# A change to a kernel

A Trainium2 kernel in Tile. Each change is traced through the code before it is run; then its result is given, and at the end why.

## The inputs

From the reference program:

~~~python
D_MODEL = 1024
BATCH = 1
SEQ = 512
DEPTH = 2
GRID_W = 64
CTX_LEN = 256
N_MIXERS = 4
EPS = 1e-6
F32 = jnp.float32
ML_HEADS = 4
ML_DK = 256
ML_DV = 512
ML_QK = ML_HEADS * ML_DK
ML_INNER = ML_HEADS * ML_DV
ML_CHUNK = 64
ML_SPLITS = (ML_QK, 2 * ML_QK, 2 * ML_QK + ML_INNER, 2 * ML_QK + 2 * ML_INNER, 2 * ML_QK + 3 * ML_INNER)
ML_PROJ = 2 * ML_QK + 3 * ML_INNER + 4 * ML_HEADS
AT_HEADS = 16
AT_KV_HEADS = 4
AT_GROUP = AT_HEADS // AT_KV_HEADS
AT_HEAD_DIM = 64
AT_WINDOW = 128
AT_BLOCK = 128
AT_Q = AT_HEADS * AT_HEAD_DIM
AT_KV = AT_KV_HEADS * AT_HEAD_DIM
AT_SPLITS = (AT_Q, AT_Q + AT_KV, AT_Q + 2 * AT_KV)
AT_PROJ = 2 * AT_Q + 2 * AT_KV
ROPE_BASE = 10000.0
SC_WIDTH = D_MODEL
SC_KSIZE = 3
SC_PROJ = 4 * SC_WIDTH
HG_EXPAND = 128
HG_HEADS = D_MODEL // HG_EXPAND
HG_FDIM = HG_HEADS * HG_EXPAND
HG_IDIM = D_MODEL
HG_HEAD_I = HG_IDIM // HG_HEADS
HG_CHUNK = 64
HG_SPLITS = (HG_FDIM, 2 * HG_FDIM, 3 * HG_FDIM, 3 * HG_FDIM + HG_IDIM)
def setup_inputs(seed: int = 0) -> dict:
    key = jax.random.key(seed)
    ks = iter(jax.random.split(key, 40))
    def nrm(shape, scale):
        return scale * jax.random.normal(next(ks), shape, F32)
    n_a, n_b, n_c, n_d = (_layers_of(m) for m in range(N_MIXERS))
    d = D_MODEL
    f_bias = jnp.linspace(3.0, 6.0, ML_HEADS, dtype=F32)
    ml_gate_b = jnp.stack([nrm((n_a, ML_HEADS), 0.1), f_bias + nrm((n_a, ML_HEADS), 0.1),
                           nrm((n_a, ML_HEADS), 0.1), f_bias + nrm((n_a, ML_HEADS), 0.1)], axis=1)
    return {
        'x': nrm((BATCH, SEQ, d), 1.0),
        'c': nrm((BATCH, d), 1.0),
        'ctx': nrm((BATCH, CTX_LEN, d), 1.0),
        'c_ctx': nrm((d,), 1.0),
        'ada_w': nrm((DEPTH, d, 3 * d), 0.5 * d ** -0.5),
        'ada_b': nrm((DEPTH, 3 * d), 0.02),
        'norm_g': 1.0 + nrm((DEPTH, d), 0.02),
        'ml_w_in': nrm((n_a, d, ML_PROJ), d ** -0.5),
        'ml_gate_b': ml_gate_b,
        'ml_head_g': 1.0 + nrm((n_a, ML_INNER), 0.02),
        'ml_w_out': nrm((n_a, ML_INNER, d), ML_INNER ** -0.5),
        'at_w_in': nrm((n_b, d, AT_PROJ), d ** -0.5),
        'at_q_g': 1.0 + nrm((n_b, AT_HEAD_DIM), 0.02),
        'at_k_g': 1.0 + nrm((n_b, AT_HEAD_DIM), 0.02),
        'at_sink': nrm((n_b, AT_HEADS), 1.0),
        'at_w_out': nrm((n_b, AT_Q, d), AT_Q ** -0.5),
        'sc_w_in': nrm((n_c, d, SC_PROJ), d ** -0.5),
        'sc_conv_w': nrm((n_c, SC_KSIZE, SC_WIDTH), SC_KSIZE ** -0.5),
        'sc_conv_b': nrm((n_c, SC_WIDTH), 0.02),
        'sc_w_out': nrm((n_c, SC_WIDTH, d), SC_WIDTH ** -0.5),
        'hg_w_in': nrm((n_d, d, HG_PROJ), d ** -0.5),
        'hg_f_b': nrm((n_d, 2, HG_FDIM), 0.1),
        'hg_lb': nrm((n_d, 2, DEPTH, HG_FDIM), 0.1),
        'hg_head_g': 1.0 + nrm((n_d, HG_IDIM), 0.02),
        'hg_w_out': nrm((n_d, HG_IDIM, d), HG_IDIM ** -0.5),
    }
def setup_inputs(seed=0):
    import zlib
    import numpy as np
    out = dict(_drawn_inputs(seed))
    spreads = {}
    factors = {'ada_b': 3.611,
     'norm_g': 8.0,
     'ml_head_g': 8.0,
     'at_q_g': 8.0,
     'at_k_g': 8.0,
     'at_sink': 8.0}
    for name, (base, spread) in spreads.items():
        noise = np.random.default_rng([zlib.crc32(name.encode()), seed]).standard_normal(out[name].shape)
        drawn = base * np.exp(spread * noise) if base else spread * noise
        out[name] = __import__('jax').numpy.asarray(drawn.astype(out[name].dtype))
    for name, factor in factors.items():
        out[name] = (out[name] * factor).astype(out[name].dtype)
    return out
~~~

## The kernel

This version passes the check below. Parts that the changes do not touch are left out, as marked.

~~~python
from contextlib import ExitStack
import concourse.bass as bass
import concourse.tile as tile
from concourse import mybir
from concourse.masks import make_identity
from concourse._compat import with_exitstack
F32 = mybir.dt.float32
F32R = mybir.dt.float32r
BF16 = mybir.dt.bfloat16
I32 = mybir.dt.int32
AF = mybir.ActivationFunctionType
ALU = mybir.AluOpType
AX = mybir.AxisListType
P = 128
D = 1024
KT = D // P
TL = 512
TC = 256
T = TL + TC
EPS = 1e-6
NH0 = 4
MAGIC = 196608.0
CLAMP = 30.0
NEG = -30000.0
BIG = -(2.0**100)
ACTN = 1
RS0 = 1.34 * 2.0**62
PASSES = ((0, 0), (0, 1), (1, 0))
@with_exitstack
def hybrid_kernel(ctx: ExitStack, tc: tile.TileContext, a: dict, out: bass.AP, dbg=None):
    nc = tc.nc
    ve, se, ge, te, sy = nc.vector, nc.scalar, nc.gpsimd, nc.tensor, nc.sync
    dbg = dbg or {}
    sb = ctx.enter_context(tc.tile_pool(name="sb", bufs=1))
    dr = ctx.enter_context(tc.tile_pool(name="dr", bufs=1, space=bass.MemoryType.DRAM))
    sb0 = tc.alloc_tile_pool(name="sb0", bufs=1, reuse_waits="tile")
    ps0 = tc.alloc_tile_pool(name="ps0", bufs=1, space=bass.MemoryType.PSUM, reuse_waits="tile")
    cnt = [0]
    def mk(pool, shape, dt, tag, bufs=1, name=None):
        cnt[0] += 1
        return pool.tile(shape, dt, tag=tag, bufs=bufs, name=f"{name or tag}{cnt[0]}")
    def t_(shape, dt, tag, bufs=1):
        return mk(sb, shape, dt, tag, bufs)
    def t0(shape, dt, tag, bufs=1):
        return mk(sb0, shape, dt, tag, bufs)
    def big(name):
        return mk(ps0, [P, 1024], F32, "big", 3, name)
    def ch(name):
        return mk(ps0, [P, 1024], F32, "ch", 1, name)
    def tmp(n=T, dt=F32):
        return t0([P, n], dt, "tmp", 5)
    def f32(ap):
        return ap.bitcast(F32)
    def copy(eng, dst, src):
        if eng is se:
            se.copy(dst, src)
        else:
            eng.tensor_copy(dst, src)
    def split(src, hi, lo, he=None, le=None):
        copy(he or se, hi, src)
        return (le or ve).tensor_sub(lo, src, f32(hi))
    def tri(dst, src, d, nb):
        sgn = 1 - 2 * d
        ge.affine_select(out=dst, in_=src, pattern=[[0, nb], [sgn, P]], compare_op=ALU.is_ge,
                         fill=NEG, base=0, channel_multiplier=-sgn)
    vga, vgb = t0([P, 3072], F32, "vga"), t0([P, 3072], F32, "vgb")
# ... lines 67 to 73 left out
    def ada0(i):
        st = stage[i % 11]
        sy.dma_start(st, a["ada"][0, i // 2, :, 1 - i % 2])
        return st
    adab = t_([P, 2, 3, KT], F32, "adab")
    sy.dma_start(adab, a["adab"])
    ng = t_([P, 2, KT], F32, "ng")
    sy.dma_start(ng, a["ng"])
    st0 = [ada0(i) for i in range(2)]
    def load_x():
        xs = [t_([P, 4, T], F32, n) for n in ("xa", "xb")]
        for j in range(KT):
            sy.dma_start(xs[j // 4][:, j % 4], a["xin"][:, j])
        return xs, [xs[j // 4][:, j % 4] for j in range(KT)]
    _, x = load_x()
    hg = t_([P, 16], F32, "hg")
    sy.dma_start(hg, a["hg"])
    gb = t_([P, 1], F32, "gb")
    sy.dma_start(gb, a["gb"])
    ones = t0([P, P], F32, "ones")
    ge.memset(ones, 1.0)
    zero = tmp()[:, 0:P]
    ge.memset(zero, 0.0)
    onesr = t_([P, P], F32R, "onesr")
    ve.tensor_copy(onesr, ones)
    zeror = t0([P, P], F32R, "zeror")
    ve.tensor_copy(zeror, zero)
    sel = []
    for d in range(2):
# ... lines 103 to 105 left out
        sel.append(s)
    ident = t_([P, P], F32, "ident")
    make_identity(nc, ident)
    rowt = t0([P, T], F32, "rowt")
    ge.memset(rowt, 1.0)
    modc = t_([P, 2, 3, KT, 2], F32, "modc")
    bp1 = t_([P, 2, KT], F32, "bp1")
    ve.tensor_scalar(bp1, adab[:, :, 1], 1.0, None, op0=ALU.add)
    def load_w(src, le=None, he=None, raw=None):
        if raw is None:
            raw = t_([P, 1024], F32, "wraw", 2)
        sy.dma_start(raw, src)
        hi = t_([P, 1024], F32R, "whi", 3)
        lo = t_([P, 1024], F32R, "wlo", 3)
        split(raw, hi, lo, he, le)
        return [w.rearrange("p (k c) -> p k c", k=4) for w in (hi, lo)]
    def load_unit(arr, le=None):
        return [load_w(arr[hf], le) for hf in range(2)]
    def after(*insts):
        st = ExitStack()
        for i in insts:
            st.enter_context(tc.issue_after(getattr(i, "ins", i)))
        return st
    def mm3(outs, w, ms, first, last):
        for i, (s, m) in enumerate(PASSES):
            for o, mv in zip(outs, ms):
                te.matmul(o, w[s], mv[m], start=first and i == 0, stop=last and i == 2)
    def rsqrt(dst, v, y, w, prev=None):
        if prev is not None:
            with after(prev):
                tbl = se.preload_act_table_set("natural_log_exp_and_others")
            with after(tbl):
                se.activation(y, v, AF.Ln)
        else:
            se.activation(y, v, AF.Ln)
        exp = se.activation(y, y, AF.Exp, scale=-0.5)
        ve.tensor_mul(w, y, y)
        ve.scalar_tensor_tensor(w, w, -0.5, v, ALU.mult, ALU.mult)
        return exp, ve.scalar_tensor_tensor(dst, w, 1.5, y, ALU.add, ALU.mult)
    def dots(layer, part, j, src, c2, vecs=(0, 1), pool=()):
        for v in vecs:
            if v in pool:
                ge.tensor_mul(src, src, c2[:, v])
                se.activation(src, src, AF.Copy, accum_out=modc[:, layer, part, j, v : v + 1])
                continue
            junk = t0([P, 1024], BF16, "junk", 1)
            ve.tensor_tensor_reduce(
                out=junk, in0=src, in1=c2[:, v], scale=1.0, scalar=0.0,
                op0=ALU.mult, op1=ALU.add, accum_out=modc[:, layer, part, j, v : v + 1])
    def mod_fix(layer, part, j, nv=2):
        m = modc[:, layer, part, j, 0:nv]
        if part == 1:
            ve.tensor_scalar(m, m, bp1[:, layer, j : j + 1], ng[:, layer, j : j + 1], op0=ALU.add, op1=ALU.mult)
        else:
            ve.tensor_scalar(m, m, adab[:, layer, part, j : j + 1], None, op0=ALU.add)
    HL = HC = None
    def hparts(k, lat=True, cx=True):
        r = []
        if lat:
            r.append((HL[:, 0, k], HL[:, 1, k]))
        if cx:
            r.append((HC[:, 0, k], HC[:, 1, k]))
        return r
    for v in range(2):
# ... lines 170 to 174 left out
    for js in parts:
        sq = tmp()
        lastsq = se.activation(sq, x[js[0]], AF.Square)
        if len(js) > 1:
            sq1 = tmp()
            se.activation(sq1, x[js[1]], AF.Square)
            lastadd = ge.tensor_add(sq, sq, sq1)
        for l, r in ((0, TL), (TL, T)):
            laststat = te.matmul(pst[:, l:r], ones, sq[:, l:r], start=(js == (0, 1)), stop=(js == (7,)))
    rstd = t0([P, T], F32, "bc0")
    v_ = tmp()
    ve.tensor_scalar(v_, pst[:, 0:T], 1.0 / D, EPS, op0=ALU.mult, op1=ALU.add)
    rstd_exp, rstd_done = rsqrt(rstd, v_, tmp(), tmp(), lastsq)
    HL = t_([P, 2, KT, TL], F32R, "HL")
    HC = t_([P, 2, KT, TC], F32R, "HC")
    wgt = t0([P, 2048], F32R, "s")
    wg = [wgt[:, i * 1024 : (i + 1) * 1024].rearrange("p (k c) -> p k c", k=KT) for i in range(2)]
    raw = t_([P, 1024], F32, "wraw", 2)
    sy.dma_start(raw, a["wg"])
    with after(lastsq, lastadd):
        split(raw, wgt[:, 0:1024], wgt[:, 1024:2048], se, ge)
    acc = [big("pqk") for _ in range(3)]
    pg = ch("pgate")
    for u in range(2):
        with after(laststat):
            te.matmul(acc[2][:, u * TL : (u + 1) * TL], zeror, wgt[:, 0:TL], start=True, stop=False)
    wq = [[None, None], [None, None]]
    for j in range(KT):
        if j % 4 == 0:
            for u in range(2):
                with after(lastsq if u == j == 0 else rstd_exp, lastadd, *([rstd_done] if j else [])):
                    wq[u][j // 4] = load_w(a["w0"][0, u, j // 4], None if j else ge,
                                           raw=t0([P, 1024], F32, "pb") if u and not j else None)
        for i in (2 * j, 2 * j + 1):
            with after(*([xr0] if j else [])):
# ... lines 210 to 214 left out
        for v, (l, r) in enumerate(((0, TL), (TL, T))):
            se.activation(hf[:, l:r], xr[:, l:r], AF.Identity,
                          scale=modc[:, 0, 1, j, v : v + 1], bias=modc[:, 0, 0, j, v : v + 1])
        split(hf[:, 0:TL], HL[:, 0, j], HL[:, 1, j], se, ge if j else ve)
        split(hf[:, TL:T], HC[:, 0, j], HC[:, 1, j], se, ge)
        st, sp = j == 0, j == KT - 1
        mm3((pg[:, 0:TL], pg[:, TL:T]), (wg[0][:, j], wg[1][:, j]), hparts(j), st, sp)
        for u in range(2):
            w = wq[u][j // 4]
            for f in range(2):
                c = slice(f * P, (f + 1) * P)
                mm3([acc[u][:, f * TL : (f + 1) * TL]], (w[0][:, j % 4, c], w[1][:, j % 4, c]), hparts(j, cx=False), st, sp)
                for i, (wi, m) in enumerate(PASSES):
                    te.matmul(acc[2][:, u * TL + f * TC : u * TL + (f + 1) * TC], w[wi][:, j % 4, c], HC[:, m, j],
                              start=False, stop=sp and f == 1 and i == 2)
    qkp = t0([P, 6144], F32R, "qkp")
    qk = qkp.rearrange("p (m f t) -> p m f t", m=4, f=2)
    for u in range(2):
        for f in range(2):
            split(acc[2][:, u * TL + f * TC : u * TL + (f + 1) * TC], qk[:, 2 * u, f, TL:T], qk[:, 2 * u + 1, f, TL:T])
    for f in range(2):
        for u in range(2):
            evac = split(acc[u][:, f * TL : (f + 1) * TL], qk[:, 2 * u, f, 0:TL], qk[:, 2 * u + 1, f, 0:TL])
    negM_d = dr.tile([64, T], F32, name="negM_d")
    mexp_d = dr.tile([64, T], F32, name="mexp_d")
    gcol = t0([P, 6, 8], F32, "gcol")
    ebcol = t0([P, 6, 8], F32, "ebcol")
    def gates(pg):
# ... lines 243 to 247 left out
        ve.tensor_scalar(t2, f, CLAMP, 0.0, op0=ALU.add, op1=ALU.min)
# ... lines 249 to 252 left out
        ve.tensor_scalar(t2, f, MAGIC, MAGIC, op0=ALU.add, op1=ALU.subtract)
        ve.tensor_sub(f, f, t2)
        def scan(dst, src, op):
            for r, (c0, l0) in ((slice(0, 32), (slice(TL, T), slice(0, TL))),
                                (slice(32, 64), (slice(T - 1, TL - 1, -1), slice(TL - 1, None, -1)))):
                ve.tensor_tensor_scan(dst[r, c0], src[r, c0], src[r, c0], 0.0, op0=op, op1=ALU.bypass)
                last = dst[r, T - 1 : T] if r.start == 0 else dst[r, TL : TL + 1]
                ve.tensor_tensor_scan(dst[r, l0], src[r, l0], src[r, l0], last, op0=op, op1=ALU.bypass)
        scan(t3, t2, ALU.add)
        scan(t2, f, ALU.add)
        fa, fb = t3, t2
        ve.tensor_scalar(f, i_, MAGIC, MAGIC, op0=ALU.add, op1=ALU.subtract)
# ... lines 265 to 274 left out
        sy.dma_start(mexp_d, fa)
        for src, dst in ((f, gcol), (i_, ebcol)):
            pt = ch("pgt")
            for b in range(6):
                te.transpose(pt[:, b * 64 : (b + 1) * 64], src[:, b * P : (b + 1) * P], ident[0:64, 0:64])
            p3 = pt[:, 0:384].rearrange("p (b c) -> p b c", b=6)
            for d in range(2):
                gates.last = ve.tensor_copy(dst[:, :, 4 * d : 4 * d + 4], p3[:, :, 32 * d : 32 * d + 4])
    def proj_ft(unit, f, name):
        pb = big(name)
        for k in range(KT):
            hi, lo = unit[k // 4]
            c = slice(f * P, (f + 1) * P)
            mm3((pb[:, 0:TL], pb[:, TL:T]), (hi[:, k % 4, c], lo[:, k % 4, c]), hparts(k), k == 0, k == KT - 1)
        return pb
    def q_k(h):
        qkp = t0([P, 6144], F32R, "qkp")
        v = qkp.rearrange("p (m f t) -> p m f t", m=4, f=2)
        for u in range(2):
            unit = load_unit(a["w0"][h, u])
            for f in range(2):
                pb = proj_ft(unit, f, "pqk")
                split(pb[:, 0:T], v[:, 2 * u, f], v[:, 2 * u + 1, f])
        return qkp, v
    def scores(v):
        s = t0([P, 3584], F32, "s")
        for b in (4, 5, 0, 1, 2, 3):
            pb = big("psc")
            ks = slice(b * P, (b + 1) * P)
            for f in range(2):
                w = (v[:, 2, f, ks], v[:, 3, f, ks])
                lat, cx = [[(v[:, 0, f, l:r], v[:, 1, f, l:r])] for l, r in ((0, TL), (TL, T))]
                if b < 4:
                    mm3((pb[:, 0:TL],), w, lat, f == 0, f == 1)
                else:
                    mm3((pb[:, 0:TL], pb[:, TL:T]), w, lat + cx, f == 0, f == 1)
            o, n = (b * TL, TL) if b < 4 else (2048 + (b - 4) * T, T)
            scores.last = se.mul(s[:, o : o + n], pb[:, 0:n], 0.0625)
        return s
    def decay(h, s, qkp):
# ... lines 315 to 318 left out
        def col(t, b, d):
            return t[:, b, 4 * d + h : 4 * d + h + 1]
        def rows(d):
            nM[d] = t0([P, T], F32, f"bc{d}")
            sy.dma_start(nM[d], negM_d[32 * d + h : 32 * d + h + 1].partition_broadcast(P))
            sy.dma_start(rowt[32 * d : 32 * d + 1], mexp_d[32 * d + h : 32 * d + h + 1])
            nD[d] = tmp()
            tri(nD[d].rearrange("p (b t) -> p b t", t=P), nM[d].rearrange("p (b t) -> p b t", t=P), d, 6)
        def ebl(d, b, *ranges):
            e = tmp()
            l, r = b * P, (b + 1) * P
            se.activation(e[:, l:r], nD[d][:, l:r], AF.Exp, bias=col(gcol, b, d))
            for lo, hi in ranges:
                se.activation(e[:, lo:hi], nM[d][:, lo:hi], AF.Exp, bias=col(gcol, b, d))
            return e
        def mul(dst, e, d, b, s_ap):
            ve.scalar_tensor_tensor(dst, e, col(ebcol, b, d), s_ap, ALU.mult, ALU.mult)
        n = 0
        def den_split(acc):
            hl = [tmp(T, F32R), tmp(T, F32R)]
            split(acc, hl[0], hl[1])
            return hl
        def den_mm(d, hl):
            nonlocal n
            for i in range(2):
                for lo, hi in ((0, TL), (TL, T)):
                    te.matmul(pd[:, lo:hi], sel[d], hl[i][:, lo:hi], start=(n == 0), stop=(n == 3))
                n += 1
# ... lines 347 to 366 left out
        hl = den_split(acc)
        yield
        pd = ch("pden")
        den_mm(1, hl)
# ... lines 371 to 386 left out
        hl = den_split(acc)
        yield
        den_mm(0, hl)
        den = tmp()[0:64]
# ... lines 391 to 419 left out
        for b in (4, 5, 0, 1, 2, 3):
# ... lines 421 to 423 left out
            pl[b] = (hi, lo)
        yield pl
    def v_proj(h, vv):
        for u in range(2):
            unit = load_unit(a["w0"][h, 2 + u], ge)
            for tp in range(3):
                pb = big("pv")
                pbv = pb.rearrange("p (b c) -> p b c", b=2)
                for b in range(2):
                    n = 2 * tp + b
                    for k in range(KT):
                        hk = [(HL[:, m, k, n * P : (n + 1) * P] if n < 4 else HC[:, m, k, (n - 4) * P : (n - 3) * P])
                              for m in range(2)]
                        w = unit[k // 4]
                        mm3((pbv[:, b, 0:256],), hk, [(w[0][:, k % 4], w[1][:, k % 4])], k == 0, k == KT - 1)
                split(pbv[:, :, 0:256], *[m[:, 2 * tp : 2 * tp + 2, u * 256 : (u + 1) * 256] for m in vv])
                yield
    def pv(vv, pl, s):
        H = s[:, 0 : 4 * T].rearrange("p (e t) -> p e t", e=4)
        ss = tmp()
        for e in range(4):
            pb = big("ppv")
            ec = slice(e * P, (e + 1) * P)
            for n, b in enumerate((4, 5, 0, 1, 2, 3)):
                hi, lo = pl[b]
# ... lines 449 to 453 left out
            if e == 0:
                se.activation(ss, pb[:, 0:T], AF.Square)
            else:
                sq = tmp()
                lastsq = se.activation(sq, pb[:, 0:T], AF.Square)
                ge.tensor_add(ss, ss, sq)
        hl = [tmp(T, F32R), tmp(T, F32R)]
        split(ss, hl[0], hl[1])
        pb = ch("pss")
        for i in range(2):
# ... lines 464 to 466 left out
        ve.tensor_scalar(v, pb[:, 0:T], 1.0 / 512, EPS, op0=ALU.mult, op1=ALU.add)
        r = t0([P, T], F32, "bc0")
        rsqrt(r, v, tmp(), tmp(), lastsq)
        for e in range(4):
            (ge if e % 2 else ve).tensor_mul(H[:, e], H[:, e], r)
        return H
    def o_z(h, finish, pre=None):
# ... lines 474 to 476 left out
        else:
            xb = t_([P, 4, T], F32, "xb")
            so_t = [xb[:, 0], xb[:, 1]]
        for half in range(2):
            uo = load_unit(a["w0"][h, 4 + 2 * half])
            so = []
            for f in range(2):
                pb = proj_ft(uo, f, "po")
                t = so_t[f]
                se.activation(t, pb[:, 0:T], AF.Tanh, scale=0.5)
                so.append(t)
                if pre:
                    pre(2 * half + f, t)
            yield
            uz = load_unit(a["w0"][h, 5 + 2 * half])
            for f in range(2):
# ... lines 493 to 495 left out
                for l, r in [(TL, T), (0, TL)] if h == 3 and e == 3 else [(0, T)]:
                    se.activation(t[:, l:r], pb[:, l:r], AF.Tanh, scale=0.5)
                    ve.scalar_tensor_tensor(t[:, l:r], t[:, l:r], 1.0, pb[:, l:r], ALU.add, ALU.mult)
                    finish(e, t, so[f], l, r)
            yield
    def w_out(h, g, parts, done=None, ws=None):
        for u in range(4):
            hi, lo = ws[u] if ws else load_w(a["wo0"][h, u], ge)
            for f in range(2):
                dt = 2 * u + f
                pb = big("pwo")
                c = slice(f * P, (f + 1) * P)
                for e in range(4):
                    mm3([pb[:, l:r] for _, l, r in parts], (hi[:, e, c], lo[:, e, c]),
                        [(g[0][:, e, l:r], g[1][:, e, l:r]) for _, l, r in parts], e == 0, e == 3)
                for v, l, r in parts:
                    ve.scalar_tensor_tensor(x[dt][:, l:r], pb[:, l:r], modc[:, 0, 2, dt, v : v + 1], x[dt][:, l:r],
                                            ALU.mult, ALU.add)
                if done:
                    done(dt)
            yield
    LAT, CTX = (0, 0, TL), (1, TL, T)
    def run(gen):
        for _ in gen:
            pass
    gates(pg)
    s = scores(qk)
    ve.tensor_scalar(hg, hg, 0.25, None, op0=ALU.mult)
    todo = [(0, 2, j, 2) for j in range(KT)] + [(1, p, j, 2 if p < 2 else 1) for p in range(3) for j in range(KT)]
    stage = [vga[:, 2048:3072], t0([P, 1024], F32, "qkt")]
    def mods(n):
        for _ in range(min(n, len(todo))):
            layer, part, j, nv = todo.pop(0)
            st = stage[len(todo) % 2]
            sy.dma_start(st, a["ada"][layer, j, :, part])
            dots(layer, part, j, st, c2, range(nv), pool=(1,) if len(todo) > 18 else ())
            mod_fix(layer, part, j, nv)
    xa = t_([P, 4, T], F32, "xa")
    def keep(e, t, so, l, r):
        ve.scalar_tensor_tensor(xa[:, e], so, 1.0, t, ALU.add, ALU.mult)
    dec = decay(0, s, qkp)
    oz = o_z(0, keep)
    next(dec)
    next(oz)
    with after(gates.last, scores.last):
        mods(4)
    next(oz)
    next(dec)
    mods(6)
    next(oz)
    next(oz)
    pl = next(dec)
    stage[1] = t0([P, 1024], F32, "pb")
    mods(4)
    vgb = t0([P, 3072], F32R, "vgb")
    vv = [t_([P, 6, 512], F32R, "xb"), vgb.rearrange("p (t e) -> p t e", t=6)]
    for _ in v_proj(0, vv):
        mods(3)
    mods(len(todo))
    H = pv(vv, pl, s)
    g = [m.rearrange("p (e t) -> p e t", e=4) for m in (t0([P, 3072], F32R, "vga"), vgb)]
    for e in range(4):
        t = tmp()
        ve.scalar_tensor_tensor(t, xa[:, e], hg[:, e : e + 1], H[:, e], ALU.mult, ALU.mult)
        split(t, g[0][:, e], g[1][:, e])
    xs, x = load_x()
    for h in range(1, NH0):
        qkp, qk = q_k(h)
        wo = w_out(h - 1, g, (LAT, CTX))
        next(wo)
        s = scores(qk)
        dec = decay(h, s, qkp)
        next(dec)
        next(wo)
        next(wo)
        next(dec)
        next(wo)
        vgs = [t0([P, 3072], F32R, n) for n in ("vga", "vgb")]
        vv = [m.rearrange("p (t e) -> p t e", t=6) for m in vgs]
        vp = v_proj(h, vv)
        next(vp)
        pl = next(dec)
        run(vp)
        H = pv(vv, pl, s)
        g = [m.rearrange("p (e t) -> p e t", e=4) for m in vgs]
        def pre(e, so, H=H):
            ve.scalar_tensor_tensor(so, so, 1.0, H[:, e], ALU.add, ALU.mult)
        def gated(e, t, so, l, r, g=g, h=h):
            t = t[:, l:r]
            ve.scalar_tensor_tensor(t, t, hg[:, 4 * h + e : 4 * h + e + 1], so[:, l:r], ALU.mult, ALU.mult)
            split(t, g[0][:, e, l:r], g[1][:, e, l:r])
        run(o_z(h, gated, pre))
    def sums(part, ss):
        _, l, r = part
        def done(dt):
            if dt == 0:
                se.activation(ss, x[0][:, l:r], AF.Square)
            else:
                sq = tmp()[:, 0 : r - l]
                done.last = se.activation(sq, x[dt][:, l:r], AF.Square)
                ve.tensor_add(ss, ss, sq)
        return done
    def norm1(part, ss, h1, prev):
        v, l, r = part
        n = r - l
        pb = ch("pstat")[:, 0:n]
        te.matmul(pb, ones, ss, start=True, stop=True)
        w = tmp()[:, 0:n]
        ve.tensor_scalar(w, pb, 1.0 / D, EPS, op0=ALU.mult, op1=ALU.add)
        rsqrt(ss, w, tmp()[:, 0:n], tmp()[:, 0:n], prev)
        for j in range(KT):
            xr, hf = tmp()[:, 0:n], tmp()[:, 0:n]
            (ge if j % 3 else ve).tensor_mul(xr, x[j][:, l:r], ss)
            ve.tensor_scalar(hf, xr, modc[:, 1, 1, j, v : v + 1], modc[:, 1, 0, j, v : v + 1], op0=ALU.mult, op1=ALU.add)
            split(hf, h1[:, 0, j], h1[:, 1, j])
    ssc, ssl = t0([P, TC], F32, "bc0"), t0([P, TL], F32, "bc1")
    w3a, w3s = t0([P, 6, 4, 256], F32R, "qkp"), t0([P, 3584], F32R, "s")
    w3b = w3s[:, 0:2048].rearrange("p (m k c) -> p m k c", m=2, k=4)
    ws = []
    for u in range(4):
        hi, lo = (w3a[:, 2 * u], w3a[:, 2 * u + 1]) if u < 3 else (w3b[:, 0], w3b[:, 1])
        raw = t_([P, 1024], F32, "wraw", 2)
        sy.dma_start(raw, a["wo0"][3, u])
        split(raw.rearrange("p (k c) -> p k c", k=4), hi, lo)
        ws.append((hi, lo))
    kunit = load_unit(a["w1"][0])
    vunit = [load_w(a["w1"][1, 0])]
    pbt = t0([P, 1792], F32R, "pb")
    raw = t_([P, 1024], F32, "wraw", 2)
    sy.dma_start(raw, a["w1"][1, 1])
    vh = [pbt[:, 0:1024], w3s[:, 2048:3072]]
    split(raw, *vh)
    vunit.append([m.rearrange("p (k c) -> p k c", k=4) for m in vh])
    sums_c, sums_l = sums(CTX, ssc), sums(LAT, ssl)
    run(w_out(3, g, (CTX,), sums_c, ws))
    HC = t_([P, 2, KT, TC], F32R, "HC")
    norm1(CTX, ssc, HC, sums_c.last)
    run(w_out(3, g, (LAT,), sums_l, ws))
    HL = t_([P, 2, KT, TL], F32R, "HL")
    norm1(LAT, ssl, HL, sums_l.last)
    ps0.release()
    sb0.release()
    sb1 = tc.alloc_tile_pool(name="sb1", bufs=1, reuse_waits="tile")
    ps1 = tc.alloc_tile_pool(name="ps1", bufs=1, space=bass.MemoryType.PSUM, reuse_waits="tile")
    def t1(shape, dt, tag, bufs=1):
        return mk(sb1, shape, dt, tag, bufs)
    def tmp1():
        return t1([P, TL], F32, "tmp1", 4)
    def bank(name, tag="b1", bufs=2):
        return mk(ps1, [P, 512], F32, tag, bufs, name)
    sy.dma_start(xs[0][:, :, TL:T], a["cs"])
    cos, sin = xs[0][:, 0:2, TL:T], xs[0][:, 2:4, TL:T]
    def two(ap):
        return ap.rearrange("p (a b) -> p a b", a=2)
    gn = t1([P, 4], F32, "gn")
    sy.dma_start(gn, a["gn"])
    ve.tensor_scalar(gn[:, 0:2], gn[:, 0:2], 0.125, None, op0=ALU.mult)
    snk = t1([P, 16], F32, "snk")
    sy.dma_start(snk, a["snk"].partition_broadcast(P))
    nsnk = t1([P, 16], F32, "nsnk")
    ve.tensor_scalar(nsnk, snk, -1.0, None, op0=ALU.mult)
    bd = t1([P, P], F32, "bd")
    sy.dma_start(bd, a["bd"])
    mraw = t1([P, 3, P], F32, "tmp1", 4)
    ge.memset(mraw, 0.0)
    for i in range(2):
        sgn = 1 - 2 * i
        ge.affine_select(out=mraw[:, 2 * i], in_=mraw[:, 2 * i], pattern=[[sgn, P]], compare_op=ALU.is_ge, fill=BIG,
                         base=0, channel_multiplier=-sgn)
    mask = t1([P, 3, P], F32R, "mask")
    ve.tensor_copy(mask, mraw)
    identr = t1([P, P], F32R, "identr")
    ve.tensor_copy(identr, ident)
    def proj1(unit, cx, dsts):
        for k in range(KT):
            w = unit[k // 4]
            for f, dst in enumerate(dsts):
                c = slice(f * P, (f + 1) * P)
                mm3((dst,), (w[0][:, k % 4, c], w[1][:, k % 4, c]), hparts(k, lat=not cx, cx=cx), k == 0, k == KT - 1)
    def heads4(unit, cx, g0, en):
        n = TC if cx else TL
        pa, pb = bank("Lq")[:, 0:n], bank("Lq")[:, 0:n]
        proj1(unit, cx, (pa, pb))
        qa, qb = t1([P, TL], F32, "qa")[:, 0:n], t1([P, TL], F32, "qb")[:, 0:n]
        s0, s1 = tmp1()[:, 0:n], tmp1()[:, 0:n]
        se.activation(s0, pa, AF.Square)
        se.mul(qa, pa, gn[:, g0 : g0 + 1])
        lastsq = se.activation(s1, pb, AF.Square)
        se.mul(qb, pb, gn[:, g0 + 1 : g0 + 2])
        en.tensor_add(s0, s0, s1)
        return qa, qb, s0, lastsq
    def rope(qa, qb, en):
        t, u = tmp1(), tmp1()
        en.tensor_mul(two(u), two(qb), sin)
        en.tensor_mul(two(t), two(qa), sin)
        en.tensor_mul(two(qa), two(qa), cos)
        en.tensor_mul(two(qb), two(qb), cos)
        ve.tensor_sub(qa, qa, u)
        ve.tensor_add(qb, qb, t)
    def regroup(qa, qb, n):
        hl = dr.tile([2, 64, 4, n], F32, name=f"hl{cnt[0]}")
        hi = t1([P, 2, TL], F32R, "qhi")[:, :, 0:n]
        for o, q in enumerate((qa, qb)):
            lo = q.bitcast(F32R)
            split(q, hi[:, o], lo)
            for m, src in enumerate((hi[:, o], lo)):
                sy.dma_start(hl[m, 32 * o : 32 * o + 32].rearrange("q i t -> (q i) t"), f32(src))
        return hl
    K1 = t1([P, 2, T], F32R, "K1")
    K2 = t1([P, 4, T], F32R, "K2")
    V = t1([P, 6, 4, P], F32R, "V")
    def keys(unit, part):
        v, l, r = part
        n = r - l
        qa, qb, s0, lastsq = heads4(unit, v == 1, 2, ve)
        yield
        pn = bank("Lss")[:, 0:n]
        te.matmul(pn, bd, s0, start=True, stop=True)
        v_, y, w = tmp1()[:, 0:n], tmp1()[:, 0:n], tmp1()[:, 0:n]
        ve.tensor_scalar(v_, pn, 1.0 / 64, EPS, op0=ALU.mult, op1=ALU.add)
        rsqrt(w, v_, y, w, lastsq)
        ve.tensor_mul(qa, qa, w)
        ve.tensor_mul(qb, qb, w)
        if v == 0:
            rope(qa, qb, ve)
        hl = regroup(qa, qb, n)
        for odd in range(2):
            b = 64 * odd
            for dst, m, p in ((K2[:, odd::2, l:r], 1, b), (K2[:, odd::2, l:r], 0, 64 - b), (K1[:, :, l:r], 0, b)):
                ge.dma_start(dst[p : p + 64], hl[m, :, odd::2])
        yield
    def values(unit, blocks):
        for b in blocks:
            pv_ = bank("Lv", "T", 2)[:, 0:256]
            for k in range(KT):
                hk = [(HL[:, m, k, b * P : (b + 1) * P] if b < 4 else HC[:, m, k, (b - 4) * P : (b - 3) * P])
                      for m in range(2)]
                w = unit[k // 4]
                mm3((pv_,), hk, [(w[0][:, k % 4], w[1][:, k % 4])], k == 0, k == KT - 1)
            p3 = pv_.rearrange("p (g e) -> p g e", g=4)
            split(p3, V[:, b, :, 0:64], V[:, b, :, 64:128])
    def queries(g):
        unit = load_unit(a["w1"][2 + 2 * g], ge if g else ve)
        qa, qb, s0, _ = heads4(unit, False, 0, ve)
        yield
        pn = bank("Lss")[:, 0:16]
        for n in range(4):
            te.matmul(pn[:, 4 * n : 4 * n + 4], s0[:, n * P : (n + 1) * P], bd[:, 0:4], start=True, stop=True)
        nrm = t1([P, 3, 16], F32, "nrm", 2)
        v, y, w = nrm[:, 0], nrm[:, 1], nrm[:, 2]
        ve.tensor_scalar(v, pn, 1.0 / 64, EPS, op0=ALU.mult, op1=ALU.add)
        ve.tensor_scalar(y.bitcast(I32), v.bitcast(I32), 1, 0x3FFFFFFF, op0=ALU.logical_shift_right, op1=ALU.bitwise_xor)
        ve.tensor_scalar(y, y, RS0, None, op0=ALU.mult)
        for _ in range(3):
            ve.tensor_mul(w, y, y)
            ve.scalar_tensor_tensor(w, w, -0.5, v, ALU.mult, ALU.mult)
            ve.scalar_tensor_tensor(y, w, 1.5, y, ALU.add, ALU.mult)
        rope(qa, qb, ve)
        hl = regroup(qa, qb, TL)
        Q = t1([P, 4, TL], F32R, "Q", 2)
        for m in range(2):
            p = 64 * (m ^ g % 2)
            ge.dma_start(Q[p : p + 64], hl[m])
        yield Q, y
    kc = keys(kunit, CTX)
    next(kc)
    values(vunit, (4, 5))
    vh = t1([P, 2, 4, 256], F32R, "Q", 2)
    raw = t_([P, 1024], F32, "wraw", 2)
    sy.dma_start(raw, a["w1"][1, 1])
    split(raw.rearrange("p (k c) -> p k c", k=4), vh[:, 0], vh[:, 1])
    vunit[1] = (vh[:, 0], vh[:, 1])
    kl = keys(kunit, LAT)
    next(kc)
    next(kl)
    next(kl)
    q0 = queries(0)
    next(q0)
    values(vunit, (0, 1, 2, 3))
    Qs, szs, Gs, wos = {0: next(q0)}, {}, {}, {}
    prow = t_([P, 6, 640], F32, "HC")
    prow2 = t1([P, 2, 640], F32, "prow2")
    prn = [0]
    szt = t1([P, 4, TC], F32, "szt")
    def prob():
        i = prn[0] % 8
        prn[0] += 1
        return prow[:, i] if i < 6 else prow2[:, i - 6]
    def gate_z(g):
        unit = load_unit(a["w1"][3 + 2 * g], ge if g else ve)
        sz = xs[1][:, :, TL:T] if g % 2 else szt
        for half in range(2):
            pz = bank("Lz")
            ts = slice(256 * half, 256 * half + 256)
            for f in range(2):
                for k in range(KT):
                    w = unit[k // 4]
                    c = slice(f * P, (f + 1) * P)
                    mm3((two(pz)[:, f],), (w[0][:, k % 4, c], w[1][:, k % 4, c]), [(HL[:, 0, k, ts], HL[:, 1, k, ts])],
                        k == 0, k == KT - 1)
            t = sz[:, half : 4 : 2]
            se.activation(t, two(pz), AF.Tanh, scale=0.5)
            ve.scalar_tensor_tensor(t, t, 1.0, two(pz), ALU.add, ALU.mult)
            yield sz
    def span(n):
        return max(n - 1, 0), min(n + 1, 3)
    def front(g, n, Q, rq):
        base = slice(0, 64) if g % 2 == 0 else slice(64, 128)
        lo_b, hi_b = span(n)
        k0, k1 = lo_b * P, (hi_b + 1) * P
        w = k1 - k0
        ts = slice(n * P, (n + 1) * P)
        nmx = t1([P, 2, 4], F32, "negm", 3)
        sums = t1([P, 4], F32, "sums", 3)
        pr = [prob()[:, 0 : w + TC] for _ in range(4)]
        for p2 in range(2):
            sc = mk(ps1, [P, 1536], F32, "sc", 1, "Lsc")
            for e in range(2):
                i = 2 * p2 + e
                lc = sc[:, 1024 : 1024 + w] if e else sc[:, 512 - w : 512]
                te.matmul(lc, Q[:, i, ts], K2[:, g, k0:k1], start=True, stop=False)
                te.matmul(lc, Q[base, i, ts], K1[base, g // 2, k0:k1], start=False, stop=False)
                if 0 < n < 3:
                    te.matmul(lc.rearrange("p (b t) -> p b t", b=3)[:, 0:3:2], identr, mask[:, 0:3:2], start=False, stop=True)
                else:
                    te.matmul(lc, identr, mask[:, 1:3] if n == 0 else mask[:, 0:2], start=False, stop=True)
                dst = sc[:, 512 + e * TC : 512 + (e + 1) * TC]
                te.matmul(dst, Q[:, i, ts], K2[:, g, TL:T], start=True, stop=False)
                te.matmul(dst, Q[base, i, ts], K1[base, g // 2, TL:T], start=False, stop=True)
            h2 = slice(2 * p2, 2 * p2 + 2)
            both = sc[:, 512 - w : 1024 + w].rearrange("p (e c) -> p e c", e=2)
            nm2 = nmx[:, 1, h2]
            ve.tensor_reduce(nmx[:, 0, h2], both, axis=AX.X, op=ALU.max, negate=True)
            ve.tensor_mul(nm2, nmx[:, 0, h2], rq[:, 4 * n + 2 * p2 : 4 * n + 2 * p2 + 2])
            ve.tensor_tensor(nm2, nm2, nsnk[:, 4 * g + 2 * p2 : 4 * g + 2 * p2 + 2], op=ALU.min)
            for e in range(2):
                i = 2 * p2 + e
                se.activation(pr[i], both[:, e], AF.Exp, bias=nmx[:, 1, i : i + 1], scale=rq[:, 4 * n + i : 4 * n + i + 1],
                              accum_out=sums[:, i : i + 1])
        es = t1([P, 4], F32, "es", 2)
        ve.tensor_add(es, snk[:, 4 * g : 4 * g + 4], nmx[:, 1])
        se.activation(es, es, AF.Exp)
        ve.tensor_add(es, es, sums)
        ve.reciprocal(es, es)
        for i in range(4):
# ... lines 841 to 846 left out
    def back(g, n, pr, sz, G):
        lo_b, hi_b = span(n)
        nl = hi_b - lo_b + 1
        ts = slice(n * P, (n + 1) * P)
        po = bank("Lpv", "po", 1)
        blocks = [(lo_b + j, j, 2 + j) for j in range(nl)] + [(4 + j, nl + j, j) for j in range(2)]
        for bi, (kb, *at) in enumerate(blocks):
            pt = bank("LT", "T", 2)
            for i in range(4):
                c = at[i % 2] * P
# ... lines 857 to 859 left out
            for m in range(2):
                te.matmul(po, V[:, kb, g], hl[:, m], start=(bi == 0 and m == 0), stop=(bi == len(blocks) - 1 and m == 1))
        ot = t1([P, 2, P], F32, "ot")
        o2 = t1([P, 2, P], F32, "o2")
        pov = po.rearrange("p (a b t) -> p a b t", a=2, b=2)
        for e in range(2):
            pp = slice(64 * e, 64 * e + 64)
            se.copy(ot[pp], pov[0:64, :, e])
            ve.tensor_add(o2[pp], ot[pp], pov[64:128, :, e])
        last = (g, n) in LASTS
        en = ve if last else ge
        en.tensor_mul(o2, o2, sz[:, n // 2 : 4 : 2, P * (n % 2) : P * (n % 2) + P])
        split(o2, G[:, 0, :, ts], G[:, 1, :, ts], se if last else ge, en)
    ve.tensor_scalar(modc[:, 1, 2, :, 0:1], modc[:, 1, 2, :, 0:1], 0.5, None, op0=ALU.mult)
    def w_out1(g, G):
        for u in range(2):
            w = [m.rearrange("p a b -> p (a b)").rearrange("p (e c) -> p e c", e=2) for m in load_w(a["wo1"][g, u], ge)]
            for f in range(4):
                dt = 4 * u + f
                pb = bank("Lwo")
                c = slice(f * P, (f + 1) * P)
                for e in range(2):
                    mm3((pb,), (w[0][:, e, c], w[1][:, e, c]), [(G[:, 0, e], G[:, 1, e])], e == 0, e == 1)
                ve.scalar_tensor_tensor(x[dt][:, 0:TL], pb, modc[:, 1, 2, dt, 0:1], x[dt][:, 0:TL], ALU.mult, ALU.add)
            yield
    def w_out_last(G):
        ws = [[m.rearrange("p a b -> p (a b)").rearrange("p (e c) -> p e c", e=2) for m in load_w(a["wo1"][3, u], ge)]
              for u in range(2)]
        for half in range(2):
            ts = slice(256 * half, 256 * half + 256)
            for u, w in enumerate(ws):
                for fp in range(2):
                    pb = bank("Lwo")
                    for b in range(2):
                        c = slice((2 * fp + b) * P, (2 * fp + b + 1) * P)
                        for e in range(2):
                            mm3((two(pb)[:, b],), (w[0][:, e, c], w[1][:, e, c]), [(G[:, 0, e, ts], G[:, 1, e, ts])],
                                e == 0, e == 1)
                    for b in range(2):
                        dt = 4 * u + 2 * fp + b
                        ve.scalar_tensor_tensor(x[dt][:, ts], two(pb)[:, b], modc[:, 1, 2, dt, 0:1], x[dt][:, ts],
                                                ALU.mult, ALU.add)
                        sy.dma_start(out[dt][:, ts], x[dt][:, ts])
                yield
    LASTS = ((3, 1), (3, 3))
    steps = [(g, n) for g in range(4) for n in range(4)]
    z0 = gate_z(0)
    next(z0)
    szs[0] = next(z0)
    pr = front(0, 0, *Qs[0])
    qg = zg = None
    for i, (g, n) in enumerate(steps):
        if n == 0:
            Gs[g] = t1([P, 2, 2, TL], F32R, "G", 2)
            if g < 3:
                qg, zg = queries(g + 1), gate_z(g + 1)
        if i + 1 < len(steps):
            g1 = steps[i + 1][0]
            nxt = front(*steps[i + 1], *Qs[g1])
        back(g, n, pr, szs[g], Gs[g])
        pr = nxt
        if g < 3:
            if n == 0:
                next(qg)
            elif n == 1:
                next(zg)
                Qs[g + 1] = next(qg)
            elif n == 2:
                szs[g + 1] = next(zg)
        if 0 < g < 3 and n >= 2 or g == 3 and n < 2:
            next(wos[g - 1])
        if n == 3 and g < 3:
            wos[g] = w_out1(g, Gs[g])
        if g == 3 and n == 1:
            wos[3] = w_out_last(Gs[3])
        if g == 3 and n >= 2:
            next(wos[3])
        if g == 3 and n == 3:
            run(wos[3])
    ps1.release()
    sb1.release()
def layout(inp):
    import numpy as np
    d = {}
    C = np.ascontiguousarray
# ... lines 945 to 950 left out
    d["hg"] = C(inp["ml_head_g"][0].reshape(16, P).T)
    def unit(w):
        return w.reshape(2, 4, P, 256).transpose(0, 2, 1, 3).reshape(2, P, 1024)
    w = inp["ml_w_in"][0]
    u0 = []
    for h in range(NH0):
        q, k = w[:, 256 * h : 256 * h + 256], w[:, 1024 + 256 * h : 1280 + 256 * h]
        vv, o, z = (w[:, 2048 * (i + 1) + 512 * h : 2048 * (i + 1) + 512 * h + 512] for i in range(3))
        u0.append([unit(m) for m in (q, k, vv[:, :256], vv[:, 256:], o[:, :256], z[:, :256], o[:, 256:], z[:, 256:])])
    d["w0"] = C(np.array(u0))
    wg = np.zeros((KT, P, P), np.float32)
# ... lines 962 to 971 left out
    def pick(c0, g):
        cols = [c0 + 64 * (4 * g + i) + idx[o] for o in range(2) for i in range(4)]
        cols = np.array(cols).reshape(2, 4, 32).transpose(0, 2, 1)
        return unit(w[:, cols.reshape(-1)])
    u1 = [pick(1024, 0), unit(w[:, 1280:1536])]
    for g in range(4):
        u1 += [pick(0, g), unit(w[:, 1536 + 256 * g : 1792 + 256 * g])]
    d["w1"] = C(np.array(u1))
    d["wo1"] = C(inp["at_w_out"][0].reshape(4, 2, P, 2, 512).transpose(0, 3, 2, 1, 4).reshape(4, 2, P, 1024))
    qg, kg = inp["at_q_g"][0].reshape(2, 32), inp["at_k_g"][0].reshape(2, 32)
    d["gn"] = C(np.stack([np.repeat(v, 4) for v in (qg[0], qg[1], kg[0], kg[1])], 1))
    d["bd"] = np.tile(np.eye(4, dtype=np.float32), (32, 32))
# ... lines 984 to 989 left out
def kernel(**inputs):
    import numpy as _np
    import concourse.bacc as _bacc
    from concourse.bass_utils import run_bass_kernel_spmd as _run
    arrays = layout({k: _np.asarray(v) for k, v in inputs.items()})
    nc = _bacc.Bacc("TRN2", target_bir_lowering=False, num_devices=1)
    aps = {k: nc.dram_tensor(k, v.shape, mybir.dt.from_np(v.dtype), kind="ExternalInput").ap() for k, v in arrays.items()}
    o = nc.dram_tensor("out_0_dram", (KT, P, TL), F32, kind="ExternalOutput").ap()
# ... lines 998 to 1003 left out
~~~

## The check

Each version is built for the chip and then run in the instruction-level simulator with its race detector on. The run must end, and the outputs must be finite and agree with the reference within bounds. A version can fail by a data race, a semaphore race, a deadlock, NaN or inf, wrong values, a read of memory that it has not written, or a refusal by the build. The simulator fills memory that was never written with NaN and refuses most reads of bytes that still belong to an earlier tile. Tile gives a tile its slot at its first write; tiles of one tag take their slots in the order in which the code first writes them, while other ready work may be reordered; a deadlock over slots is found when the kernel is built.

## Change 1, to the kernel above

~~~diff
--- before.py
+++ after.py
@@ -608,7 +608,7 @@
             (ge if j % 3 else ve).tensor_mul(xr, x[j][:, l:r], ss)
             ve.tensor_scalar(hf, xr, modc[:, 1, 1, j, v : v + 1], modc[:, 1, 0, j, v : v + 1], op0=ALU.mult, op1=ALU.add)
             split(hf, h1[:, 0, j], h1[:, 1, j])
-    ssc, ssl = t0([P, TC], F32, "bc0"), t0([P, TL], F32, "bc1")
+    ssc, ssl = t0([P, TC], F32, "bc0"), t0([P, 2, TC], F32, "bc1")
     w3a, w3s = t0([P, 6, 4, 256], F32R, "qkp"), t0([P, 3584], F32R, "s")
     w3b = w3s[:, 0:2048].rearrange("p (m k c) -> p m k c", m=2, k=4)
     ws = []
@@ -626,13 +626,11 @@
     vh = [pbt[:, 0:1024], w3s[:, 2048:3072]]
     split(raw, *vh)
     vunit.append([m.rearrange("p (k c) -> p k c", k=4) for m in vh])
-    sums_c, sums_l = sums(CTX, ssc), sums(LAT, ssl)
-    run(w_out(3, g, (CTX,), sums_c, ws))
-    HC = t_([P, 2, KT, TC], F32R, "HC")
-    norm1(CTX, ssc, HC, sums_c.last)
-    run(w_out(3, g, (LAT,), sums_l, ws))
-    HL = t_([P, 2, KT, TL], F32R, "HL")
-    norm1(LAT, ssl, HL, sums_l.last)
+    HC, HL = t_([P, 2, KT, TC], F32R, "HC"), t_([P, 2, KT, TL], F32R, "HL")
+    for part, ss, h1 in ((CTX, ssc, HC), ((0, 0, TC), ssl[:, 0], HL[:, :, :, 0:TC]), ((0, TC, TL), ssl[:, 1], HL[:, :, :, TC:TL])):
+        sums_p = sums(part, ss)
+        run(w_out(3, g, (part,), sums_p, ws))
+        norm1(part, ss, h1, sums_p.last)
     ps0.release()
     sb0.release()
     sb1 = tc.alloc_tile_pool(name="sb1", bufs=1, reuse_waits="tile")
@@ -666,16 +664,20 @@
     ve.tensor_copy(mask, mraw)
     identr = t1([P, P], F32R, "identr")
     ve.tensor_copy(identr, ident)
-    def proj1(unit, cx, dsts):
+    def proj1(unit, h, dsts):
         for k in range(KT):
             w = unit[k // 4]
             for f, dst in enumerate(dsts):
                 c = slice(f * P, (f + 1) * P)
-                mm3((dst,), (w[0][:, k % 4, c], w[1][:, k % 4, c]), hparts(k, lat=not cx, cx=cx), k == 0, k == KT - 1)
-    def heads4(unit, cx, g0, en):
+                mm3((dst,), (w[0][:, k % 4, c], w[1][:, k % 4, c]), [(h[:, 0, k], h[:, 1, k])], k == 0, k == KT - 1)
+    def heads4(unit, cx, g0, en, steps=1):
         n = TC if cx else TL
         pa, pb = bank("Lq")[:, 0:n], bank("Lq")[:, 0:n]
-        proj1(unit, cx, (pa, pb))
+        for i in range(steps):
+            if i:
+                yield
+            ts = slice(n // steps * i, n // steps * (i + 1))
+            proj1(unit, (HC if cx else HL)[:, :, :, ts], (pa[:, ts], pb[:, ts]))
         qa, qb = t1([P, TL], F32, "qa")[:, 0:n], t1([P, TL], F32, "qb")[:, 0:n]
         s0, s1 = tmp1()[:, 0:n], tmp1()[:, 0:n]
         se.activation(s0, pa, AF.Square)
@@ -707,9 +709,9 @@
     def keys(unit, part):
         v, l, r = part
         n = r - l
-        qa, qb, s0, lastsq = heads4(unit, v == 1, 2, ve)
+        qa, qb, s0, lastsq = yield from heads4(unit, v == 1, 2, ve, 2 - v)
         yield
-        pn = bank("Lss")[:, 0:n]
+        pn = bank("Lss", "po", 1)[:, 0:n]
         te.matmul(pn, bd, s0, start=True, stop=True)
         v_, y, w = tmp1()[:, 0:n], tmp1()[:, 0:n], tmp1()[:, 0:n]
         ve.tensor_scalar(v_, pn, 1.0 / 64, EPS, op0=ALU.mult, op1=ALU.add)
@@ -736,7 +738,7 @@
             split(p3, V[:, b, :, 0:64], V[:, b, :, 64:128])
     def queries(g):
         unit = load_unit(a["w1"][2 + 2 * g], ge if g else ve)
-        qa, qb, s0, _ = heads4(unit, False, 0, ve)
+        qa, qb, s0, _ = yield from heads4(unit, False, 0, ve)
         yield
         pn = bank("Lss")[:, 0:16]
         for n in range(4):
@@ -766,12 +768,14 @@
     split(raw.rearrange("p (k c) -> p k c", k=4), vh[:, 0], vh[:, 1])
     vunit[1] = (vh[:, 0], vh[:, 1])
     kl = keys(kunit, LAT)
+    next(kl)
     next(kc)
+    values(vunit, (0, 1))
     next(kl)
     next(kl)
     q0 = queries(0)
     next(q0)
-    values(vunit, (0, 1, 2, 3))
+    values(vunit, (2, 3))
     Qs, szs, Gs, wos = {0: next(q0)}, {}, {}, {}
     prow = t_([P, 6, 640], F32, "HC")
     prow2 = t1([P, 2, 640], F32, "prow2")
~~~

### Trace

1. The hunks in order.
 - `ssl` becomes `[P, 2, TC]` in tag `bc1`.
 - `HC` and `HL` are both named before the last `w_out`. One loop runs sums, `w_out(3)` and `norm1` for context, latent columns 0:256 and latent columns 256:512.
 - `proj1` takes a view `h` in place of the flag `cx`.
 - `heads4` becomes a generator with `steps`, filling column slices of its two `b1` banks.
 - `keys` uses `yield from` with `2 - v` steps, and its `Lss` bank moves from tag `b1` to tag `po`, bufs 1.
 - `queries` uses `yield from` with one step.
 - The driver adds a `next(kl)` before `next(kc)` and splits `values` for the latent blocks into (0, 1) and (2, 3).

2. Shape and space of `ssl`. `ssl[:, 0]` and `ssl[:, 1]` are each `[P, 256]` F32. The tile takes 2048 bytes per partition, as `[P, TL]` did, and tag `bc1` already holds `[P, T]`, 3072 bytes. Is any half read unwritten? `done(0)` writes all of `ss` by `se.activation(ss, x[0][:, l:r], AF.Square)`, with r-l = 256. The adds for dt 1..7 and `te.matmul(pb, ones, ss, ...)` follow. Each half is written before it is read, and `pb = ch("pstat")[:, 0:256]` matches it in width.

3. Early naming of `HC` and `HL`. Could an old reader see the new tiles? The closure users of the old ones are `v_proj`, `proj_ft` and `hparts`, and `run(o_z(3, ...))` has ended by then. `w_out` reads `g`, `ws`, `x` and `modc` only. A slot is given at the first write: `HC` in the first `norm1`, `HL` in the second. Both follow the old readers in code, and Tile orders the reuse.

4. The loop by hand.
 - Trip 1, (1, 512, 768): `pb[:, 512:768]` lies in the second bank of a `big` tile. `x[dt][:, 512:768]` is updated and `h1 = HC`, so `h1[:, 0, j]` is `[P, 256]`.
 - Trip 2, (0, 0, 256): `pb[:, 0:256]`, `modc` index v = 0, and h1 is `HL[:, :, :, 0:256]`.
 - Trip 3, (0, 256, 512): `pb[:, 256:512]` of a fresh tile, one bank, started at e = 0 and i = 0, stopped at e = 3 and i = 2. h1 is `HL[:, :, :, 256:512]`.
 The three trips cover 0:768 once each, so no residual is added twice and every column of `HL` is written. `hf` is 256 wide, which agrees with `split`.

5. Do the weights last for a third pass? `ws` lives in `w3a` (tag `qkp`) and `w3s` (tag `s`). No later tile of those tags is made before `sb0.release()`. `vh` occupies `w3s[:, 2048:3072]`, beside `w3b` at 0:2048. `g` is in `vga`/`vgb`, which nothing rewrites in the loop. The weights hold.

6. Slots of tag `tmp` (5) and `ch` (1). `norm1` takes w, y and the scratch, then pairs `xr`, `hf`. The next trip's squares come later in code. Each tile's readers need only tiles already written: `rsqrt` needs w first, and `split` needs `hf`. The next `pstat` waits for the `tensor_scalar` that reads the previous one. `prev` is `sums_p.last`, set at dt = 7 of the same trip and earlier on ScalarE, so the `after` edge points backwards. No cycle forms.

7. Generator counts.
 - `kc` has v = 1, so steps = 1 and no yield inside `heads4`: two nexts, as its two yields ask.
 - `kl` has v = 0, so steps = 2: yield after half 0, yield after the squares, final yield. The driver makes three `next(kl)` calls.
 - `queries` has steps 1, hence two nexts for `q0` and for each later `qg`.
 The return tuple passes through `yield from` intact. No other caller of `heads4` or `proj1` is printed.

8. `proj1` slices. For `kl`, n = 512 gives ts 0:256 and 256:512. `h[:, 0, k]` is `[P, 256]`, equal to `pa[:, ts]`. For `kc`, ts is 0:256 on `HC`. Does the second half's start spoil the first half, since both lie in one 2 KiB bank? By the Trainium skill on PSUM, `first_mm` clears the written-bits of the whole bank but leaves the data. Half 0 has stopped at k = 7 with no addition pending, so its sums stay. `pa` and `pb`, whose groups are open together, are separate banks.

9. PSUM slots while `kl` is suspended. Its `pa` and `pb` hold both `b1` slots. What runs before the second `next(kl)`? `next(kc)` takes `Lss` in `po`, and `values(vunit, (0, 1))` takes `T`. Neither asks for `b1`, so the suspicion of a slot deadlock meets `bank("Lss", "po", 1)` and ends there. `kl`'s own `Lss` reuses `po` after `kc`'s `tensor_scalar` has read it. `q0` takes `b1` after `kl`'s squares and muls. The `po` tile of `back` comes later. Banks total b1 2 + T 2 + po 1 + sc 3 = 8. Since `po` is first met before `sc`, `sc` may land on other banks, but it stays bank-sized and the uses inside it are relative.

10. SBUF tags of phase 1. Does `kl`'s first half claim `qa`, `qb` or `tmp1` while `kc` still needs them? Those `t1` calls come after the `for i in range(steps)` loop, so they are made in the second `next(kl)`, after `kc` has run `regroup`. `qhi` likewise serves `kc` first. `tmp1` tiles therefore come in the old order: `kc` s0, s1, v_, y, w, then `kl`.

11. Weights of phase 1. `whi`/`wlo` have 3 slots: `kunit` two, `vunit[0]` one. `queries(0)` loads two, written after `kl`'s second half in code, so the two `kunit` slots free without `values(2, 3)`. `vunit[0]` stays until that call. `vunit[1]` was moved to tag `Q` before `values(0, 1)`, and `q0`'s Q takes the other of two slots. The uses of `pbt` and `w3s` after `sb0.release()` are only in `values(vunit, (4, 5))`, still placed before the first `next(kl)`. The order of first creation of `sb1` tags is unchanged, so nothing new is written ahead of that read.

12. Blocks 0 and 1 read `HL[:, m, k, 0:256]`, and blocks 2 and 3 read 256:512, all written in step 4. `V[:, b]` is written once for each b. `prow` in tag `HC` comes after all `HC` readers. Lines of `front` and `back` are left out; the diff does not touch them.

13. Weighing. No fault follows from the printed lines. The riskiest new access is the pair of `b1` banks held across `next(kc)` and `values(0, 1)`. `bank("Lss", "po", 1)` closes its slot side, and the completed first group closes its written-bit side. What remains is the order of reuse across pools that the builder chooses. The forecast is that the version passes.

Verdict before the run: it passes the check (chance of passing: 90 in 100).

### Result

The version passed the check.

## Why change 1 passed

A near version deadlocked:

~~~text
DeadlockException: Deadlock detected!
Tile Lss846_7705 (needed by I-7706, InstMatmult from kernel.py::715) is waiting for a slot of tag 'b1' of pool 'ps1' (bufs=2); all of that tag's slots are held by Lq844_7655, Lq845_7656.
Tile whi891_8060 (needed by I-8062, InstTensorCopy from kernel.py::56) is waiting for a slot of tag 'whi' of pool 'sb' (bufs=3); all of that tag's slots are held by whi865_7886, whi868_7892, whi888_8054.
Tile wraw920_8309 (needed by I-8310, InstDMACopy from kernel.py::117) is waiting for a slot of tag 'wraw' of pool 'sb' (bufs=2); all of that tag's slots are held by wraw890_8058, wraw917_8303.
[cut]
~~~

From that version to this one:

~~~diff
--- before.py
+++ after.py
@@ -712,5 +712,5 @@
         qa, qb, s0, lastsq = yield from heads4(unit, v == 1, 2, ve, 2 - v)
         yield
-        pn = bank("Lss")[:, 0:n]
+        pn = bank("Lss", "po", 1)[:, 0:n]
         te.matmul(pn, bd, s0, start=True, stop=True)
         v_, y, w = tmp1()[:, 0:n], tmp1()[:, 0:n], tmp1()[:, 0:n]
~~~

The break point is the driver's new first `next(kl)`. It writes half of each of the `pa`, `pb` banks and then suspends, so the latent generator holds both slots of `b1` while `next(kc)` still has its norm to do. The squares and `se.mul(qa, pa, ...)` that free those banks come only in the second `next(kl)`. They also write `qa` and `qb`, tags with one slot, still held by the context keys until `regroup`, which needs the norm from `Lss`.

With `Lss` in `b1` that closes a cycle: `Lss` waits for the `Lq` pair, the `Lq` pair for `qa`/`qb`, and those for `Lss`. The near version's message shows the first edge: `Lss846_7705` waits while `Lq844_7655` and `Lq845_7656` hold all of `b1`. The other edges are read from the code. The waits on `whi` and `wraw` are likely consequences.

`bank("Lss", "po", 1)` takes a slot that nobody holds at that point. `values(vunit, (0, 1))` takes `T`, also outside `b1`. The deciding rule comes from the message and the code: a tile needs a free slot of its tag at its first write. The second half's start in a shared bank clears written-bits, not data (the Trainium skill on PSUM), and the first half has already finished accumulating.

The trace in hindsight. The forecast was right. Step 9 decided it: both `b1` slots are held by the suspended `kl`, and neither `next(kc)` nor `values(vunit, (0, 1))` asks for that tag. Recounted: three `next(kl)` for two steps, two `next(kc)`, 2 + 2 + 1 + 3 = 8 banks, and column ranges that cover 768 once. Step 10 noted that `qa` and `qb` are claimed later, but did not join this to step 9, so the full cycle was not drawn. The result settles the doubt left in step 13 about slot order across pools as far as build and simulator go; a chip was not run.

To carry over. When a generator is made to suspend halfway through filling PSUM tiles, list the tags of which it still holds all slots, and check that nothing run before its resumption, on which its own evacuation depends (here through the single-slot tiles `qa` and `qb`), needs a slot of those tags.
